# A change to a kernel

A Trainium2 kernel in raw Bass. Each change is traced through the code before it is run; then its result is given, and at the end why.

## The inputs

From the reference program:

~~~python
D_MODEL = 1024
BATCH = 1
SEQ = 512
DEPTH = 2
HEAD_DIM = 64
EPS = 1e-6
NEG_INF = -1e30
A_HEADS = 8
A_BRANCHES = ((128, 1), (512, 4), (2048, 16))
T5_BUCKETS = 32
T5_MAX_DIST = 1024
B_HEADS = 8
B_Q_RANK = 768
B_KV_RANK = 256
B_NOPE = 64
B_ROPE = 32
B_V = 64
ROPE_BASE = 10000.0
ATTN_BLOCK = 128
C_GROUPS = 8
C_GROUP_W = 64
C_CHUNK = 128
C_WIDTH = C_GROUPS * C_GROUP_W
D_HEADS = 8
GRID_W = 64
NA_ROWS = 8
NA_COLS = 16
FFN_HIDDEN = -(-8 * D_MODEL // (3 * 256)) * 256
A_WIDTH = A_HEADS * HEAD_DIM
D_WIDTH = D_HEADS * HEAD_DIM
EVEN_IN = 3 * A_WIDTH + B_Q_RANK + B_KV_RANK + B_ROPE
EVEN_MIX = A_WIDTH + B_HEADS * B_V
ODD_IN = 2 * C_WIDTH + 3 * D_WIDTH
ODD_MIX = C_WIDTH + D_WIDTH
N_EVEN = (DEPTH + 1) // 2
N_ODD = DEPTH // 2
DEPTH_2 = 1
HEAD_SIZE = 64
D_RWKV = D_MODEL
N_HEADS_RWKV = D_RWKV // HEAD_SIZE
DECAY_RANK = 64
AAA_RANK = 64
GATE_RANK = 128
VRES_RANK = 32
D_CONV = D_MODEL
CONV_WIDTH = 31
D_FF = 4 * D_MODEL
RMS_EPS = 1e-6
LN_EPS = 1e-5
DEPTH_3 = 1
def setup_inputs(seed=0):
    out = dict(first_inputs(seed))
    for name, value in second_inputs(seed + 1).items():
        if name != "x":
            out[name + "_2"] = value
    for name, value in third_inputs(seed + 2).items():
        if name != "x":
            out[name + "_3"] = value
    return out
def setup_inputs(seed=0):
    import zlib
    import numpy as np
    out = dict(_drawn_inputs(seed))
    spreads = {}
    factors = {'w_decay_up_2': 5.265,
     'k_k_2': 2.712,
     'gn_gain_2': 4.637,
     'gn_bias_2': 8.0,
     'conv_b_2': 8.0,
     'conv_ln_gain_2': 4.426,
     'conv_ln_bias_2': 8.0,
     'rel_bias_3': 6.65,
     'norm_mix_g_3': 3.576,
     'm_conv_w_3': 3.237,
     'm_conv_b_3': 200.0,
     'm_norm_g_3': 27.861,
     'da_lambda_3': 8.0,
     'da_norm_g_3': 25.915,
     'norm_ffn_g_3': 4.461,
     'ffn_conv_b_3': 4.79,
     'norm_ple_g_3': 200.0,
     'w_ple_gate_3': 28.744,
     'norm_final_g_3': 24.369,
     'p_3': 8.0,
     'w_ple_3': 8.0}
    for name, (base, spread) in spreads.items():
        noise = np.random.default_rng([zlib.crc32(name.encode()), seed]).standard_normal(out[name].shape)
        drawn = base * np.exp(spread * noise) if base else spread * noise
        out[name] = __import__('jax').numpy.asarray(drawn.astype(out[name].dtype))
    for name, factor in factors.items():
        out[name] = (out[name] * factor).astype(out[name].dtype)
    return out
~~~

## The kernel

This version passes the check below. Parts that the changes do not touch are left out, as marked.

~~~python
import math
from contextlib import ExitStack
import numpy as np
import concourse.bass as bass
from concourse import mybir
F32 = mybir.dt.float32
F32R = mybir.dt.float32r
ACT = mybir.ActivationFunctionType
ALU = mybir.AluOpType
AX = mybir.AxisListType.X
P = 128
S = 512
ST = S // P
D = 1024
DT = D // P
# ... lines 16 to 23 left out
NEG = -1e30
# ... lines 25 to 30 left out
        self.sem = ctx.enter_context(nc.semaphore(name))
        self.step, self.credit = step, credit
        self.base = credit * step
    def done(self, n):
        return (n + 1) * self.step + self.base
    def freed(self, n, depth):
        return (n + 1 - depth) * self.step + self.base
    def advance(self, n):
        self.base += n * self.step
# ... lines 40 to 50 left out
def constants():
# ... lines 52 to 57 left out
    out["c_logtimes"] = np.tile(np.where(times > 0, np.log(np.maximum(times, 1)), NEG).astype(f), (8, 1))
    out["c_causal_d"] = np.tile(np.where(d <= 0, 0, NEG).astype(f), (8, 1))
# ... lines 60 to 71 left out
    sq = [i == j, np.ones((P, P), bool), i + j == P - 1, same,
# ... lines 73 to 86 left out
NTOP = 4
# ... lines 88 to 98 left out
def build(nc, a, out, scratch, stop=None):
    top = ExitStack()
    with top:
        counts = []
        def sem(name, step=1, credit=0):
# ... lines 104 to 117 left out
        dve_took = sem("dve_took")
        act_half = sem("act_half")
        dve_half = sem("dve_half")
        loaded = sem("loaded", 16)
        vecs_here = sem("vecs_here", 16)
        bands_here = sem("bands_here", 16)
        padded = sem("padded", 16)
# ... lines 125 to 130 left out
        tail_sq = sem("tail_sq")
        tail_hi = sem("tail_hi")
        tail_sum = sem("tail_sum")
# ... lines 134 to 137 left out
        turned = sem("turned")
# ... lines 139 to 158 left out
        mq = {n: sem("mq_" + n, 16 if n == "table" else 1) for n in ("table", "sq", "sum", "lo", "stat", "root", "ready", "kpe")}
# ... lines 160 to 162 left out
        en = {n: sem("en_" + n) for n in ("turned", "p_t", "ple", "rounded", "cut", "stat", "root", "scaled", "sg", "sig", "xdone", "sq", "sum", "y", "col", "rcol",
                                          "out_act", "out_dve")}
        mx = {n: sem("mx_" + n, 16 if n in ("spilled", "back") else 1) for n in ("both", "stat", "root", "shaped", "hi", "lo", "rounded", "cut", "act", "dve", "glu", "prod", "own", "zsum", "mean",
# ... lines 166 to 184 left out
        sqsum, r_row = work[:, 2, :], work[:, 3, :]
        r_col = sb(top, "r_col", [P, ST])
        squares = sb(top, "squares", [P, NTOP, P])
# ... lines 188 to 193 left out
        bank = [top.enter_context(nc.psum_tensor(f"bank{i}", [P, S], F32)) for i in range(8)]
# ... lines 195 to 207 left out
        def plain(w, kt, c0, cols, k0=0):
# ... lines 209 to 214 left out
        def paired(w, n, width, second, c0=0):
# ... lines 216 to 224 left out
        def run_ahead(sp, g, used, between=None):
# ... lines 226 to 233 left out
        def tail_on_act(act, n, gain, both=None):
            act.wait_ge(dve_took.sem, dve_took.done(n))
            if n >= 3:
                act.wait_ge(tail_sum.sem, tail_sum.done(n - 3))
            if both:
                act.activation(work[:, n % 2, :] if n else both["one"], x[:, n, :], ACT.Square)
                act.activation(both["tmp"][n % 2] if n else sqsum, x[:, n, :], ACT.Square, scale=both["gain"](n)).then_inc(tail_sq.sem, 1)
            else:
                act.activation(work[:, n % 2, :] if n else sqsum, x[:, n, :], ACT.Square).then_inc(tail_sq.sem, 1)
            if gain:
                act.activation(h_hi[:, n, :], x[:, n, :], ACT.Copy, scale=gain(n)).then_inc(tail_hi.sem, 1)
        def tail_on_dve(dve, n, gain):
            dve.wait_ge(tail_hi.sem, tail_hi.done(n))
            dve.scalar_tensor_tensor(h_cut[:, n, :], x[:, n, :], gain(n), h_hi[:, n, :].bitcast(F32), ALU.mult, ALU.subtract)
        def tail_on_pool(pool, both=None):
            pool.wait_ge(tail_sq.sem, tail_sq.done(0))
            for n in range(1, DT):
                pool.wait_ge(tail_sq.sem, tail_sq.done(n))
                if both:
                    pool.tensor_tensor(both["one"], both["one"], work[:, n % 2, :], ALU.add)
                pool.tensor_tensor(sqsum, sqsum, both["tmp"][n % 2] if both else work[:, n % 2, :], ALU.add)
                pool.drain().then_inc(tail_sum.sem, 1)
        def tail_over(gain):
            tail_sq.advance(DT)
            tail_sum.advance(DT - 1)
            if gain:
                tail_hi.advance(DT)
        def root_on_act(act, eps_col=0):
            act.wait_ge(summed.sem, summed.done(0))
            act.activation(r_row, bank[7][:], ACT.Sqrt, bias=eps[:, eps_col:eps_col + 1], scale=1.0 / D)
            act.activation(r_col[:], bank[6][:, 0:ST], ACT.Sqrt, bias=eps[:, eps_col:eps_col + 1], scale=1.0 / D).then_inc(rooted.sem, 1)
        def sums_on_pe(pe, joined=False):
            if joined:
                pe.wait_ge(joined_sums.sem, joined_sums.done(0))
            nc.tensor.matmul(bank[7][:], ones, sqsum, start=True, stop=True)
            for t in range(ST):
                last = nc.tensor.matmul(bank[6][:, t:t + 1], sqsum[:, t * P:(t + 1) * P], ones[:, 0:1], start=True, stop=True)
            last.then_inc(summed.sem, 1)
        def project(g, lo, hi=None, src=None, cut_here=(), scalar=None, vector=None, kts=None, group=1, tiles=None, mode="ch", cols=None,
# ... lines 273 to 279 stand in the diff
            nxt = plan[g["at"] + 1] if g["at"] + 1 < len(plan) and g.get("ahead", True) else None
            cut_next = split and nxt is not None and nxt["split"] and not nxt["fresh"]
            if cut_next:
                nxt["precut"] = True
            fresh = split and not g.get("precut")
            cut_here = list(cut_here)
            kts = kts or (lambda j: (0, len(lo)))
# ... lines 287 to 295 left out
            for t, f, ms in ((act_took, scalar, scalar_tiles), (dve_took, vector, vector_tiles)):
# ... lines 297 to 311 left out
            def here(dve, j, i=None):
                slot = slot_of(j)
                dve.wait_ge(weights_here[slot].sem, weights_here[slot].done(g["dmas"] * (j // 2 + 1) - 1) + (0 if i is None else i * (16 * g["dmas"])))
            def pe_slab(pe, j, i=None):
# ... lines 316 to 333 left out
                for m, size in enumerate(sizes):
                    ps = bank[half[j] * 4 + m]
                    if rms and i is None and j == 1 and m == 2:
                        pe.wait_ge(rooted.sem, rooted.done(0))
                    if pe_wait:
                        pe_wait(pe, j, m)
                    order = k_order or range(nk)
                    for k in order:
# ... lines 342 to 344 left out
                        if mode_of(j) == "ch":
                            to, wc, ac = ps[0:size, :], slice(off, off + size), slice(0, None)
                        else:
                            to, wc, ac = ps[:, 0:width], slice(0, width), slice(m * P, (m + 1) * P)
                        if split:
                            parts = [(w_hi[:, k, wc], hi[k0 + k][:, ac]), (w_hi[:, k, wc], lo[k0 + k][:, ac]), (w[:, k, wc], hi[k0 + k][:, ac])]
                        else:
                            parts = [(w[:, k, wc], lo[k0 + k][:, ac])]
                        for q, (p_w, p_a) in enumerate(parts):
                            lhs, rhs = (p_w, p_a) if mode_of(j) == "ch" else (p_a, p_w)
# ... lines 355 to 361 stand in the diff
                if not final[j] or len(tiles(j)) < 3:
                    if at_two:
                        at_two()
                    at_two = None
                if not final[j]:
                    return
                add = 0 if i is None else i
                jj = j if i is None else i * 2 + j
                n_own = up_to[j]
                for m in range(len(tiles(j))):
                    if at_two and m == 2:
                        at_two()
                    if m in ms(j):
                        eng.wait_ge(tile_done.sem, tile_done.done(cum[j] + m) + add * 8)
                        ps = bank[half[j] * 4 + m]
                        last = f(eng, jj, m, ps, n_own if i is None else i * up_to[2] + n_own, j % 2)
                        if last is not None:
                            last.then_inc(t.sem, 1)
                        if tail and t is dve_took and n_own > 0:
                            tail_on_dve(eng, n_own - 1, tail)
# ... lines 382 to 416 left out
            def round_first(act):
                if fresh:
                    here(act, 0)
                    for part in slab_halves():
                        act.activation(ring_hi[:, s0, part], ring[:, s0, part], ACT.Copy).then_inc(rounded.sem, 1)
                for k in cut_here:
                    if outer and k >= 16:
                        act.wait_ge(tile_done.sem, tile_done.done(cum[2 * (k // 8 - 1)] - 1))
                    act.activation(hi[k], src[k], ACT.Copy).then_inc(rounded.sem, 1)
            def cut_tiles(dve, j):
                if j < n:
                    k0, nk = kts(j)
                    for k in range(k0, k0 + nk):
                        if k in cut_here and first_of[k] == j:
                            dve.wait_ge(rounded.sem, rounded.done(skip + cut_here.index(k)))
                            dve.tensor_tensor(lo[k], src[k], hi[k].bitcast(F32), ALU.subtract).then_inc(cut_acts.sem, 1)
# ... lines 433 to 437 left out
            def cut_and_take(dve):
# ... lines 439 to 443 left out
                if join is not None:
                    dve.scalar_tensor_tensor(sqsum, join, EPS, sqsum, ALU.mult, ALU.add).then_inc(joined_sums.sem, 1)
                if fresh:
                    for q, part in enumerate(slab_halves()):
                        dve.wait_ge(rounded.sem, rounded.done(q))
                        last = dve.tensor_tensor(ring_cut[:, s0, part], ring[:, s0, part], ring_hi[:, s0, part].bitcast(F32), ALU.subtract)
                    last.then_inc(cut.sem, 1)
# ... lines 451 to 456 stand in the diff
                    dve_first(dve)
                take(0)
                if dve_second:
                    dve_second(dve)
                if looped:
                    with dve.Fori(0, pairs) as i:
# ... lines 463 to 466 left out
                for j in range(2 + 2 * pairs if looped else 2, n):
# ... lines 468 to 470 left out
                    if dve_body:
                        dve_body(dve, j)
# ... lines 473 to 477 left out
                if tail:
                    tail_on_dve(dve, DT - 1, tail)
# ... lines 480 to 503 left out
            with nc.Block() as block:
# ... lines 505 to 548 left out
                if tail or pool_body or pool_tail:
                    @block.gpsimd
                    def _(pool):
                        if pool_body:
                            if rms:
                                pool.wait_ge(scaled.sem, scaled.done(0))
                            over_slabs(pool, lambda e, j, i=None: pool_body(e, j if i is None else i * 2 + j))
# ... lines 556 to 562 left out
            if split:
                rounded.advance(skip + len(cut_here))
                cut.advance(n)
                cut_acts.advance(len(cut_here))
            if rms:
                summed.advance(1)
                rooted.advance(1)
# ... lines 570 to 575 stand in the diff
                t.advance(up_to[n])
        def norm(src, n, gain, dst, eps_col=0, shift=None, tail=None):
            sq, root = h_hi_f, r_row
            with nc.Block() as block:
                @block.scalar
                def _(act):
                    for k in range(n):
                        act.activation(sq[:, k, :], src[:, k, :], ACT.Square).then_inc(squared.sem, 1)
# ... lines 584 to 590 left out
                def _(pe):
                    for k in range(n):
                        pe.wait_ge(squared.sem, squared.done(k))
                        last = nc.tensor.matmul(bank[0][:], ones, sq[:, k, :], start=k == 0, stop=k == n - 1)
                    last.then_inc(summed.sem, 1)
                @block.vector
                def _(dve):
# ... lines 598 to 600 left out
                    for k in range(n):
# ... lines 602 to 605 left out
                        if tail:
                            last.then_inc(dve_took.sem, 1)
# ... lines 608 to 621 left out
        def tok_to_ch(src, tiles, take, extra_act=None):
            with nc.Block() as block:
                @block.tensor
                def _(pe):
                    for k in range(tiles):
                        if k >= 4:
                            pe.wait_ge(dve_took.sem, dve_took.done(k - 4))
                        for t in range(ST):
                            last = nc.tensor.transpose(bank[k % 4][:, t * P:(t + 1) * P], src[:, t, k * P:(k + 1) * P], ident)
                        last.then_inc(turned.sem, 1)
                @block.vector
                def _(dve):
                    for k in range(tiles):
                        dve.wait_ge(turned.sem, turned.done(k))
                        take(dve, k, bank[k % 4]).then_inc(dve_took.sem, 1)
# ... lines 637 to 640 left out
        def load_stage(*pairs):
            with nc.Block() as block:
                @block.sync
                def _(sp):
                    for dst, src in pairs:
                        sp.dma_start(dst, src).then_inc(loaded.sem, 16)
# ... lines 647 to 674 left out
        def attention(pairs, rows, q_of, k_of, scale, v_of, vdim, store, band=None, ops=None, causal=False, wide=None, at=h, beneath=None, each_pair=None, act_extra=None, dve_extra=None):
            U, AHEAD = 8, 2
            with ExitStack() as ctx:
# ... lines 678 to 696 left out
                with nc.Block() as block:
# ... lines 698 to 732 left out
                    def _(dve):
# ... lines 734 to 742 left out
                        def peak(i, u):
# ... lines 744 to 750 left out
                            else:
                                dve.tensor_reduce(negmax[:, b:b + 1], sc_ps[u % 4][:], AX, ALU.max, negate=True).then_inc(maxed.sem, 1)
# ... lines 753 to 777 left out
                    def _(act):
                        def expo(i, u):
# ... lines 780 to 782 left out
                            act.activation(probs[:, u % 4, 0:keys(u)], biased[:, b, 0:keys(u)] if band is not None else sc_ps[u % 4][:], ACT.Exp,
                                           bias=negmax[:, b:b + 1], scale=1.0 if band is None else -1.0, accum_out=den[:, u:u + 1]).then_inc(exped.sem, 1)
# ... lines 785 to 821 left out
        def ev_words(c, cols=512):
# ... lines 823 to 831 left out
        def split_k(w, chunks, cols=1024):
# ... lines 833 to 876 left out
        def ple_words(sp, slot):
            return [sp.dma_start(slot[:, 0:ST * 256].rearrange("p (t c) -> p t c", t=ST), a["p_3"].rearrange("(t p) c -> p t c", p=P)),
                    sp.dma_start(slot[:, ST * 256:ST * 256 + 2 * D].rearrange("p (k c) -> p k c", k=2), a["w_ple_3"].rearrange("(k p) c -> p k c", p=P))]
# ... lines 880 to 886 left out
        def toeplitz_rows(band, table, hd):
            return band[:, hd, :], bass.AP(tensor=table.tensor, offset=hd * P * (2 * S - 1), ap=[[1, P], [1, BAND]])
        lay0 = ExitStack()
        q_a, q_a_cut = sb_both(lay0, "q_a", [P, 4, S])
        k_a_, v_a, v_b = (sb(lay0, n_, [P, 4, S]) for n_ in ("k_a0", "v_a", "v_b"))
        c_qkv, c_qkv_cut = sb_both(lay0, "c_qkv", [P, 8, S])
        c_hi_f, c_hi = sb_both(lay0, "c_hi", [P, 8, S])
        o_tok = c_hi_f[:, 0:4, :]
        q_b, k_b = h[0:96, :, :], h_hi_f[0:96, :, :]
        band_raw = ring[:].rearrange("p s c -> p (s c)")[:, 0:8 * BAND].rearrange("p (h j) -> p h j", h=8)
        band_a = pool_words[:, 0:8 * BAND].rearrange("p (h j) -> p h j", h=8)
        with ExitStack() as ctx:
            xtok = h[:].rearrange("p k s -> p (k s)").rearrange("p (t d) -> p t d", t=ST)
            flat_of = lambda t: t[:].rearrange("p k s -> p (k s)")
            onehot = flat_of(k_a_)[0:32, :].rearrange("p (n c) -> p n c", n=2)
# ... lines 902 to 916 stand in the diff
                    sp.dma_start(rpb[:, 48:79], a["od_rpb"].rearrange("h r c -> (h r) c")).then_inc(grid_stored.sem, 16)
                    sp.wait_ge(dve_half.sem, dve_half.done(3))
                    sp.dma_start(tab_a[:, 0, :], toep[:, 0, 0:2 * S - 1]).then_inc(rows_stored.sem, 16)
                    sp.dma_start(tab_d[:, 0, :], toep[0:4, 1, 0:2 * S - 1]).then_inc(stored.sem, 16)
                    sp.wait_ge(grid_stored.sem, grid_stored.done(0))
# ... lines 922 to 986 stand in the diff
            consts_made.advance(1)
            turned.advance(DT + 4)
            dve_took.advance(DT)
            dve_half.advance(4)
        def cut_beneath(g, tiles):
            slot = g["s0"]
            halves = [slice(0, SLAB // 2), slice(SLAB // 2, SLAB)]
            def on_act(act, i, u):
                if i == 2 and 2 <= u < 6:
                    src, lo, hi = tiles[u - 2]
                    act.activation(hi, src, ACT.Copy).then_inc(early_hi.sem, 1)
# ... lines 998 to 1002 left out
            def on_dve(dve, i, u):
                if i == 2 and 3 <= u < 7:
                    src, lo, hi = tiles[u - 3]
                    dve.wait_ge(early_hi.sem, early_hi.done(u - 3))
                    dve.tensor_tensor(lo, src, hi.bitcast(F32), ALU.subtract)
                if i == 3 and u in (2, 4):
                    part = halves[u // 2 - 1]
                    dve.wait_ge(early_hi.sem, early_hi.done(3 + u // 2))
                    last = dve.tensor_tensor(ring_cut[:, slot, part], ring[:, slot, part], ring_hi[:, slot, part].bitcast(F32), ALU.subtract)
# ... lines 1012 to 1021 left out
        def upright(band, heads, here, ops, add=None, raw=None):
# ... lines 1023 to 1025 left out
            with nc.Block() as block:
# ... lines 1027 to 1039 left out
                def _(dve):
                    for c in range(0, n, 2):
                        to, ps = write(dve, c)
                        if add is None:
                            dve.tensor_copy(to, ps).then_inc(dve_took.sem, 1)
                        else:
                            dve.tensor_tensor(*(v.rearrange("p (a c) -> p a c", c=64) for v in (to, ps)),
                                              add[:].unsqueeze(1).broadcast_to([P, width // 64, 64]), ALU.add).then_inc(dve_took.sem, 1)
# ... lines 1048 to 1065 left out
        def ending(gain):
# ... lines 1067 to 1083 left out
            with ExitStack() as ctx:
                p_t, ple, sg, otok = sb(ctx, "p_t", [P, 2, S]), sb(ctx, "ple", [P, DT, S]), sb(ctx, "sg3", [P, DT, S]), sb(ctx, "otok", [P, ST, D])
                sq_last = work[:, 0, :]
                with nc.Block() as block:
# ... lines 1088 to 1097 left out
                    def _(pe):
# ... lines 1099 to 1102 left out
                        for k in P_TILES:
                            for t in range(ST):
                                last = nc.tensor.transpose(tile_of(k)[:, t * P:(t + 1) * P], p_tok[:, t, k * P:(k + 1) * P], ident)
                            last.then_inc(en["turned"].sem, 1)
                        nc.tensor.matmul(bank[6][:], ones, sqsum, start=True, stop=True).then_inc(en["stat"].sem, 1)
# ... lines 1108 to 1147 left out
                    def _(act):
# ... lines 1149 to 1154 left out
                        act.activation(r_row, bank[6][:], ACT.Sqrt, bias=eps[:, 0:1], scale=1.0 / D).then_inc(en["root"].sem, 1)
# ... lines 1156 to 1158 left out
                        def after(n):
# ... lines 1160 to 1165 left out
                            act.activation(sq_last if n == DT - 1 else work[:, n % 2, :] if n else sqsum, x[:, n, :], ACT.Square).then_inc(en["sq"].sem, 1)
# ... lines 1167 to 1175 left out
                        act.activation(r_col[:], bank[7][:, 0:ST], ACT.Sqrt, bias=eps[:, 0:1], scale=1.0 / D).then_inc(en["rcol"].sem, 1)
# ... lines 1177 to 1222 left out
        def heads_to_channels(t, ss, factor, take, first=None, then=None):
            with nc.Block() as block:
# ... lines 1225 to 1237 left out
                def _(dve):
# ... lines 1239 to 1246 left out
                    for k in (0, 2):
# ... lines 1248 to 1250 left out
                        last.then_inc(dve_half.sem, 1)
                    for k in range(4):
                        dve.wait_ge(turned.sem, turned.done(k))
# ... lines 1254 to 1257 left out
                def _(pe):
                    for k in range(4):
# ... lines 1260 to 1263 left out
                        last.then_inc(turned.sem, 1)
# ... lines 1265 to 1411 left out
        def rwkv(rkv, a_t, ld, gate):
# ... lines 1413 to 1419 left out
            with ExitStack() as ctx:
# ... lines 1421 to 1442 left out
                heads = [slice(0, 64), slice(64, 128)]
# ... lines 1444 to 1478 left out
                with nc.Block() as block:
                    @block.tensor
                    def _(pe):
# ... lines 1482 to 1508 left out
                        def turned(to, src):
# ... lines 1510 to 1592 left out
                    def _(dve):
# ... lines 1594 to 1640 left out
                        for T in range(TURNS + 1):
# ... lines 1642 to 1702 left out
                            if not new:
                                def split_half(n):
                                    dve.wait_ge(early_hi.sem, early_hi.done(n))
                                    part = halves[n]
# ... lines 1707 to 1903 left out
        def mixing_front(z, gl, rkv, lo, keep, r_final, ld, a_t):
# ... lines 1905 to 1958 left out
            with nc.Block() as block:
# ... lines 1960 to 2024 left out
                        act.activation(tmp[k % 2] if k else total, z[:, k, :], ACT.Square).then_inc(mx["sq"].sem, 1)
# ... lines 2026 to 2076 left out
                def _(dve):
# ... lines 2078 to 2119 left out
                    for k in range(DT + 1):
                        if k < DT:
                            dve.scalar_tensor_tensor(h[:, k, :], x[:, k, :], gain_fm[:, k:k + 1], r_both, ALU.mult, ALU.mult).then_inc(mx["shaped"].sem, 1)
                        if k > 0:
                            until(dve, "hi", k - 1)
                            dve.scalar_tensor_tensor(h_cut[:, k - 1, :], h[:, k - 1, :], mod[:, k - 1:k], h_hi[:, k - 1, :].bitcast(F32),
                                                     ALU.add, ALU.subtract).then_inc(mx["lo"].sem, 1)
# ... lines 2127 to 2131 left out
                    for k in range(DT):
                        dve.scalar_tensor_tensor(x[:, k, :], x[:, k, :], vec("final1", k), r_final, ALU.mult, ALU.mult).then_inc(mx["xr"].sem, 1)
                    for q, (sl, m, kind, t) in enumerate(tiles):
                        ps = bank[q % BANKS]
                        if sl == NS:
# ... lines 2137 to 2141 left out
                            if kind == "g":
                                tile_here(dve, q)
                                until(dve, "act", act_of[first[NS - 1] + 3])
                                dve.tensor_tensor(gl[:, t, :], gl[:, t, :], ps[:], ALU.mult).then_inc(mx["dve"].sem, 1)
# ... lines 2146 to 2150 left out
                        if kind == "glu" and m >= 2:
                            n = 2 * t + m - 2
                            until(dve, "act", act_of[q])
                            dve.tensor_tensor(gl[:, n, :], bank[(q - 2) % BANKS][:], gl[:, n, :], ALU.mult).then_inc(mx["dve"].sem, 1)
                            ready.append(n)
                            spare[0] -= COST["glu"]
                        elif kind in ("rkv", "lo"):
# ... lines 2158 to 2163 left out
                            dve.scalar_tensor_tensor(to, ps[:], keep[:, n:n + 1], to, ALU.mult, ALU.add).then_inc(mx["dve"].sem, 1)
                            if kind == "lo" and m == 1:
                                dve.drain().then_inc(mx["lo_in"].sem, 1)
# ... lines 2167 to 2172 left out
                        if q == MEAN_AT - 1:
# ... lines 2174 to 2178 left out
                            last.then_inc(mx["zsum"].sem, 1)
                            until(dve, "mean", 0)
                            for k in range(DT):
                                dve.tensor_tensor(z[:, k, :], z[:, k, :], row, ALU.subtract).then_inc(mx["centered"].sem, 1)
# ... lines 2183 to 2186 left out
                def _(pool):
# ... lines 2188 to 2193 left out
                    pool.drain().then_inc(mx["partsum"].sem, 1)
                    until(pool, "sq", 0)
                    for k in range(1, DT):
                        until(pool, "sq", k)
                        pool.tensor_tensor(total, total, tmp[k % 2], ALU.add)
                        pool.drain().then_inc(mx["sqsum"].sem, 1)
# ... lines 2200 to 2207 left out
        def gated_ffn(g_gu, g_down, tail, with_modulation=False):
            with ExitStack() as ctx:
# ... lines 2210 to 2216 left out
                def silu(act, j):
                    for m in range(2):
                        act.wait_ge(dve_took.sem, dve_took.done(j * 4 + m))
# ... lines 2220 to 2224 left out
                early = cut_early(hidden, hidden_cut, hidden_hi, lambda act: act.wait_ge(dve_took.sem, dve_took.done(15)))
# ... lines 2226 to 2259 left out
                project(g_gu, hcut, hhi, rms=True, vector=gate_and_mul, act_body=gu_act, pool_body=gu_pool, early=early,
                        sp_body=gu_sp, pe_body=gu_pe, pe_wait=gu_pe_wait, dve_body=gu_dve, sp_last=lambda sp: fetch(sp, GU - 2))
# ... lines 2262 to 2286 left out
                def both_squares(act):
                    for n in range(DT):
                        act.wait_ge(dve_took.sem, dve_took.done(n))
# ... lines 2290 to 2292 left out
                        act.activation(ada_w[:, n % 2, :] if n else sum_fx, x[:, n, :], ACT.Square, scale=vec("final1", n)).then_inc(both_sq.sem, 1)
# ... lines 2294 to 2300 left out
                down_background(g_down, hidden, hidden_cut, hidden_hi,
                                dict(sp_body=down_sp, act_body=down_act, pool_body=down_pool, pe_body=down_pe, pe_wait=down_pe_wait, dve_body=down_dve,
# ... lines 2303 to 2309 left out
        with lay0:
            with ExitStack() as ctx:
# ... lines 2312 to 2318 left out
                def swapped_columns(dve, j, words):
# ... lines 2320 to 2352 left out
                def c_on_act(act, j):
                    if j in (1, 2):
                        for k in range(4 * j - 4, 4 * j):
                            act.wait_ge(dve_took.sem, dve_took.done(k))
# ... lines 2357 to 2359 left out
                            act.activation(ssq[:, k // 6, :] if k in (0, 6) else work[:, k % 2, :], c_qkv[:, k, :], ACT.Square).then_inc(mq["sq"].sem, 1)
# ... lines 2361 to 2368 left out
                def c_on_pool(pool, j):
# ... lines 2370 to 2374 left out
                def c_on_dve(dve, j):
                    if j in (2, 3):
                        for k in range(4 * j - 8, 4 * j - 4):
                            until(dve, "sq", k)
                            dve.scalar_tensor_tensor(c_qkv_cut[:, k, :], c_qkv[:, k, :], c_gain(k), c_hi[:, k, :].bitcast(F32), ALU.mult, ALU.subtract).then_inc(mq["lo"].sem, 1)
# ... lines 2380 to 2404 left out
                def roots_read(pe, j, m):
                    if j == 6 and m == 1:
                        until(pe, "root", 0)
                def rows_gone(eng):
                    eng.wait_ge(rows_stored.sem, rows_stored.done(0))
                    eng.wait_ge(stored.sem, stored.done(1))
                def table_here(sp, j):
# ... lines 2412 to 2422 stand in the diff
                    mq[name].advance(n)
            def to_o_tok(dve, i, u, ps, r):
                return dve.tensor_scalar(o_tok[:, u // 2, (i * 2 + u % 2) * HD:(i * 2 + u % 2 + 1) * HD], ps[:, 0:HD], r, None, ALU.mult)
            def bands_in(sp):
                for hd in range(8):
                    sp.dma_start(*toeplitz_rows(band_raw, tab_a, hd)).then_inc(bands_a.sem, 16)
# ... lines 2429 to 2431 left out
            attention(4, 96, lambda i: q_b[:, 2 * i:2 * i + 2, :], lambda i: k_b[:, 2 * i:2 * i + 2, :], 96 ** -0.5,
                      lambda i, u, t: v_b[:, t, (i * 2 + u % 2) * HD:(i * 2 + u % 2 + 1) * HD], HD, to_o_tok, wide=(q_b_hi, k_b_hi, h_cut, h_hi), at=c_qkv,
                      beneath=bands_in)
            tok_to_ch(o_tok, 4, lambda dve, k, ps: dve.tensor_copy(c_hi_f[:, 4 + k, :], ps[:]))
# ... lines 2436 to 2440 left out
            cut_act, cut_dve, cut_over = cut_beneath(g_ev_out, [(c_hi_f[:, k, :], c_hi[:, k, :], c_qkv_cut[:, k, :]) for k in range(4, 8)])
# ... lines 2442 to 2447 left out
            project(g_ev_out, [b[:, k, :] for b, n in ((q_a_cut, 0), (c_hi, 4)) for k in range(n, n + 4)], [c_qkv_cut[:, k, :] for k in range(8)],
                    src=[b[:, k, :] for b, n in ((q_a, 0), (c_hi_f, 4)) for k in range(n, n + 4)],
                    cut_here=range(4), k_order=[4, 5, 6, 7, 0, 1, 2, 3], vector=add_to_x, tail=lambda k: vec("norm_ffn0", k))
        gated_ffn(g_gu0, g_down0, lambda k: vec("norm_mix1", k))
        with ExitStack() as lay1:
# ... lines 2453 to 2460 left out
            with ExitStack() as ctx:
# ... lines 2462 to 2521 left out
                def mix_and_turn(pe):
                    pe.wait_ge(dve_took.sem, dve_took.done(7))
# ... lines 2524 to 2530 left out
                    for k in range(4):
                        for t in range(ST):
                            last = nc.tensor.transpose(bank[k][:, t * P:(t + 1) * P], o_tok[:, t, k * P:(k + 1) * P], ident)
                        last.then_inc(mg["turned"].sem, 1)
# ... lines 2535 to 2548 left out
                project(g_od_in, hcut, hhi, rms=True, scalar=keep_od, scalar_tiles=lambda j: () if j in (2, 3) else (0, 1, 2, 3),
                        vector=lambda dve, j, m, ps, n, s: dve.tensor_tensor((q_d, k_d)[j - 2][:, m, :], ps[:], r_row, ALU.mult),
                        vector_tiles=lambda j: (0, 1, 2, 3) if j in (2, 3) else (), mode=lambda j: "ch" if j in (2, 3) else "tok", cols=lambda j: 512,
                        sp_body=words_here, sp_last=lambda sp: bands_of(sp, early_heads), sp_end=late_bands, pe_body=turn_weights, pe_wait=weights_taken,
                        act_body=gating_on_act, dve_body=gating_on_dve, pe_tail=mix_and_turn, dve_tail=gate, act_tail=turned_out)
# ... lines 2554 to 2574 left out
        with ExitStack() as blk2:
            with ExitStack() as lay2:
# ... lines 2577 to 2586 left out
                def x_back(sp, j):
                    if j == 1:
                        for k in range(DT):
                            sp.dma_start(x[:, k, :], spill(k)).then_inc(mx["back"].sem, 16)
                def add_modulated(dve, j, m, ps, n, s):
                    if n == 0:
                        dve.wait_ge(mx["back"].sem, mx["back"].done(DT - 1))
                    return dve.scalar_tensor_tensor(x[:, n, :], ps[:], mod[:, 16 + n:17 + n], x[:, n, :], ALU.mult, ALU.add)
                project(g_out2, [rkv_cut[:, k, :] for k in range(DT)] + [z_cut[:, k, :] for k in range(DT)], [rkv_cut[:, DT + k, :] for k in range(2 * DT)],
                        src=[rkv[:, k, :] for k in range(DT)] + [z[:, k, :] for k in range(DT)], cut_here=range(2 * DT), kts=g_out2["kts"], group=2,
# ... lines 2597 to 2617 left out
        with ExitStack() as lay3:
            (hm, hm_cut), (hd_t, hd_cut) = sb_both(lay3, "hm", [P, MH, S]), sb_both(lay3, "hd", [P, MH, S])
            r_keep = sb(lay3, "r_keep", [P, S])
            with ExitStack() as mid:
# ... lines 2622 to 2624 left out
                with ExitStack() as ctx:
# ... lines 2626 to 2658 left out
                    def prepare_on_act(act, j):
# ... lines 2660 to 2671 left out
                        if j == 5:
                            act.wait_ge(dve_took.sem, dve_took.done(11))
# ... lines 2674 to 2841 left out
            project(g_gates3, hcut + [b[:, k, :] for b in (hm_cut, hd_cut) for k in range(4)], hhi + [branch_hi[:, k, :] for k in range(DT)],
                    src=[None] * DT + branches, cut_here=range(DT, 2 * DT), kts=g_gates3["kts"], vector=gate_or_join, act_body=gate3, dve_body=final_x)
# ... lines 2844 to 2929 left out
~~~

## The check

Each version is built for the chip and then run in the instruction-level simulator with its race detector on. The run must end, and the outputs must be finite and agree with the reference within bounds. A version can fail by a data race, a semaphore race, a deadlock, NaN or inf, wrong values, a read of memory that it has not written, or a refusal by the build. The simulator fills memory that was never written with NaN and refuses most reads of bytes that still belong to an earlier tile.

## Change 1, to the kernel above

~~~diff
--- before.py
+++ after.py
@@ -273,7 +273,7 @@
                     looped=False, scalar_tiles=(0, 1, 2, 3), vector_tiles=(0, 1, 2, 3), outer=False, rms=False, tail=None, act_body=None,
                     pool_body=None, early=None, late_from=DT, sp_body=None, pe_body=None, pe_wait=None, dve_body=None, sp_last=None,
                     act_tail=None, pool_tail=None, join=None, both=None, dve_first=None, dve_second=None, slab_pre=None, pe_tail=None, dve_tail=None,
-                    sp_end=None, k_order=None):
+                    sp_end=None, k_order=None, add_squares=None):
             split = hi is not None
             assert split == g["split"]
             n, s0 = g["n"], g["s0"]
@@ -355,7 +355,9 @@
                             last = nc.tensor.matmul(to, lhs, rhs, start=st and q == 0, stop=sp_ and q == len(parts) - 1)
                     off += size
                     last.then_inc(tile_done.sem, 1)
-                    if rms and i is None and j == 0 and m == 1:
+                    if rms and i is None and j == 0 and m == (2 if add_squares else 1):
+                        if add_squares:
+                            pe.wait_ge(tail_sum.sem, tail_sum.done(0))
                         sums_on_pe(pe, join is not None)
             def taker(eng, taking, j, i=None, at_two=None):
                 t, f, ms, up_to = taking
@@ -451,6 +453,8 @@
                 cut_tiles(dve, 0)
                 cut_slab(dve, 1)
                 cut_tiles(dve, 1)
+                if add_squares:
+                    add_squares(dve)
                 if rms:
                     reciprocals(dve)
                 if dve_first:
@@ -570,6 +574,8 @@
                 scaled.advance(1)
             if join is not None:
                 joined_sums.advance(1)
+            if add_squares:
+                tail_sum.advance(1)
             if tail:
                 tail_over(tail)
             for t, _, _, up_to in takers:
@@ -902,15 +908,21 @@
             mask8, toep = (flat_of(t)[0:8, :].rearrange("p (n c) -> p n c", n=2) for t in (v_a, v_b))
             rpb, table = q_a[0:120, 0, 0:127], q_a[0:32, 1, 0:16]
             gain0 = lambda k: vec("norm_mix0", k)
-            sq = [c_hi_f[:, k, :] for k in range(DT)]
             halves = [slice(0, SLAB // 2), slice(SLAB // 2, SLAB)]
             with nc.Block() as block:
                 @block.sync
                 def _(sp):
-                    for dst, src in ((xtok, a["x"].rearrange("(t p) d -> p t d", p=P)),
-                                     (squares[:], a["c_squares"][:, 0:NTOP * P].rearrange("p (n q) -> p n q", n=NTOP))):
+                    half_x = [slice(0, D // 2), slice(D // 2, D)]
+                    x_of = lambda part: a["x"][:, part].rearrange("(t p) d -> p t d", p=P)
+                    for dst, src in ((squares[:], a["c_squares"][:, 0:NTOP * P].rearrange("p (n q) -> p n q", n=NTOP)),
+                                     (xtok[:, :, half_x[0]], x_of(half_x[0]))):
                         sp.dma_start(dst, src).then_inc(loaded.sem, 16)
                     sp.dma_start(vecs[:], a["vecs"]).then_inc(vecs_here.sem, 16)
+                    sp.dma_start(xtok[:, :, half_x[1]], x_of(half_x[1])).then_inc(mx["back"].sem, 16)
+                    for dst, src in ((table[:, 0:8], a["t5_bias"]), (table[:, 8:12], a["rel_bias_3"]),
+                                     (onehot[:, 0, :], a["c_onehot_a"]), (onehot[:, 1, :], a["c_onehot_d"]),
+                                     (mask8[:, 0, :], a["c_logtimes"]), (mask8[:, 1, :], a["c_causal_d"])):
+                        sp.dma_start(dst, src).then_inc(padded.sem, 16)
                     for j in range(2):
                         issue(sp, g_ev_in, j, (0, j))
                     sp.wait_ge(consts_made.sem, consts_made.done(0))
@@ -922,65 +934,59 @@
                     sp.dma_start(grid_rows.rearrange("h (r c) -> (h r) c", c=127), rpb).then_inc(stored.sem, 16)
                 @block.tensor
                 def _(pe):
-                    pe.wait_ge(padded.sem, padded.done(5))
-                    for n, (c0, heads) in enumerate(((0, 8), (0, 8), (8, 4), (8, 4))):
-                        nc.tensor.matmul(bank[4 + n][0:heads, :], table[:, c0:c0 + heads], onehot[:, n // 2, n % 2 * S:n % 2 * S + S],
-                                         start=True, stop=True).then_inc(turned.sem, 1)
                     pe.wait_ge(loaded.sem, loaded.done(1))
                     for k in range(DT):
-                        if k >= 4:
-                            pe.wait_ge(dve_half.sem, dve_half.done(k - 4))
+                        if k == 4:
+                            pe.wait_ge(mx["back"].sem, mx["back"].done(0))
                         for t in range(ST):
                             last = nc.tensor.transpose(bank[k][:, t * P:(t + 1) * P], xtok[:, t, k * P:(k + 1) * P], ident)
                         last.then_inc(turned.sem, 1)
+                    pe.wait_ge(padded.sem, padded.done(5))
+                    for n, (c0, heads) in enumerate(((0, 8), (0, 8), (8, 4), (8, 4))):
+                        pe.wait_ge(dve_took.sem, dve_took.done(n))
+                        nc.tensor.matmul(bank[n][0:heads, :], table[:, c0:c0 + heads], onehot[:, n // 2, n % 2 * S:n % 2 * S + S],
+                                         start=True, stop=True).then_inc(turned.sem, 1)
                 @block.vector
                 def _(dve):
-                    dve.wait_ge(padded.sem, padded.done(5))
+                    dve.wait_ge(vecs_here.sem, vecs_here.done(0))
+                    for k in range(DT):
+                        dve.wait_ge(turned.sem, turned.done(k))
+                        dve.tensor_copy(x[:, k, :], bank[k][:]).then_inc(dve_took.sem, 1)
+                        if k >= 2:
+                            tail_on_dve(dve, k - 2, gain0)
+                    for k in (DT - 2, DT - 1):
+                        tail_on_dve(dve, k, gain0)
                     for n, heads in enumerate((8, 8, 4, 4)):
-                        dve.wait_ge(turned.sem, turned.done(n))
+                        dve.wait_ge(turned.sem, turned.done(DT + n))
                         cols = slice(n % 2 * S, n % 2 * S + S)
-                        dve.tensor_tensor(toep[0:heads, n // 2, cols], bank[4 + n][0:heads, :], mask8[0:heads, n // 2, cols],
+                        dve.tensor_tensor(toep[0:heads, n // 2, cols], bank[n][0:heads, :], mask8[0:heads, n // 2, cols],
                                           ALU.add).then_inc(dve_half.sem, 1)
-                    for k in range(DT):
-                        dve.wait_ge(turned.sem, turned.done(4 + k))
-                        dve.tensor_copy(x[:, k, :], bank[k][:]).then_inc(dve_took.sem, 1)
-                    dve.wait_ge(vecs_here.sem, vecs_here.done(0))
-                    dve.drain()
-                    for k in range(DT):
-                        tail_on_dve(dve, k, gain0)
                     for n, part in enumerate(halves):
                         dve.wait_ge(early_hi.sem, early_hi.done(n))
                         last = dve.tensor_tensor(ring_cut[:, 0, part], ring[:, 0, part], ring_hi[:, 0, part].bitcast(F32), ALU.subtract)
                     last.then_inc(cut.sem, 1)
                 @block.scalar
                 def _(act):
-                    for dst, src in ((table[:, 0:8], a["t5_bias"]), (table[:, 8:12], a["rel_bias_3"]),
-                                     (onehot[:, 0, :], a["c_onehot_a"]), (onehot[:, 1, :], a["c_onehot_d"]),
-                                     (mask8[:, 0, :], a["c_logtimes"]), (mask8[:, 1, :], a["c_causal_d"])):
-                        act.dma_start(dst, src).then_inc(padded.sem, 16)
                     act.wait_ge(vecs_here.sem, vecs_here.done(0))
                     for k in range(DT):
                         act.wait_ge(dve_took.sem, dve_took.done(k))
                         act.activation(h_hi[:, k, :], x[:, k, :], ACT.Copy, scale=gain0(k)).then_inc(tail_hi.sem, 1)
+                    for k in range(DT):
+                        act.activation(c_hi_f[:, k, :], x[:, k, :], ACT.Square)
                     act.wait_ge(weights_here[0].sem, weights_here[0].done(g_ev_in["dmas"] - 1))
                     for part in halves:
                         act.activation(ring_hi[:, 0, part], ring[:, 0, part], ACT.Copy).then_inc(early_hi.sem, 1)
-                    for k in range(DT):
-                        act.activation(sq[k], x[:, k, :], ACT.Square).then_inc(tail_sq.sem, 1)
                 @block.gpsimd
                 def _(pool):
                     for c, v in enumerate((EPS, LN_EPS, GN_EPS, EPS * EPS)):
                         pool.memset(eps[:, c:c + 1], v)
                     pool.memset(rpb, 0.0).then_inc(consts_made.sem, 1)
-                    for k in range(1, DT):
-                        pool.wait_ge(tail_sq.sem, tail_sq.done(k))
-                        pool.tensor_tensor(sqsum, sqsum if k > 1 else sq[0], sq[k], ALU.add)
-                        pool.drain().then_inc(tail_sum.sem, 1)
             assert g_ev_in["s0"] == 0
             g_ev_in["precut"] = True
-            tail_over(gain0)
+            tail_hi.advance(DT)
             early_hi.advance(2)
             loaded.advance(2)
+            mx["back"].advance(1)
             vecs_here.advance(1)
             padded.advance(6)
             grid_stored.advance(1)
@@ -2412,11 +2418,14 @@
                     if j == 1:
                         rows_gone(sp)
                         sp.dma_start(cs[:], a["c_turn"]).then_inc(mq["table"].sem, 16)
+                def sum_squares(dve):
+                    dve.tensor_reduce(sqsum, c_hi_f[:].rearrange("p k s -> p s k"), AX, ALU.add)
+                    dve.drain().then_inc(tail_sum.sem, 1)
                 project(g_ev_in, hcut + [c_qkv_cut[:, k, :] for k in range(DT)], hhi + [c_hi[:, k, :] for k in range(DT)], rms=True, kts=g_ev_in["kts"],
                         vector=take_ev, vector_tiles=lambda j: () if j in (5, 8) else (0, 1, 2, 3), scalar=keep_v,
                         scalar_tiles=lambda j: (0, 1, 2, 3) if j in (5, 8) else (), tiles=lambda j: [64] if j == 4 else [P] * 4,
                         mode=lambda j: "tok" if j in (5, 8) else "ch", cols=lambda j: 64 if j == 4 else 512, sp_body=table_here, pe_body=c_on_pe,
-                        pe_wait=roots_read, act_body=c_on_act, dve_body=c_on_dve, pool_body=c_on_pool, slab_pre=swapped_columns)
+                        pe_wait=roots_read, act_body=c_on_act, dve_body=c_on_dve, pool_body=c_on_pool, slab_pre=swapped_columns, add_squares=sum_squares)
                 rows_stored.advance(1)
                 stored.advance(2)
                 for name, n in dict(table=1, sq=DT, sum=6, lo=DT, stat=1, root=1, ready=1, kpe=1).items():
~~~

### Trace

Step 1. Hunks in order.
- `project` gains `add_squares`.
- In `pe_slab`, `sums_on_pe` moves from m=1 to m=2 of slab 0 and gains a wait on `tail_sum` when `add_squares` is set. It touches banks 6 and 7 and `sqsum`.
- In `cut_and_take`, `add_squares(dve)` runs before `reciprocals`.
- After the block, `tail_sum.advance(1)`.
- In the input block's sync queue, x comes as two column halves (`loaded`, then `mx["back"]`). The six small tables move here from the scalar queue, still on `padded`.
- PE: the eight transposes come first, into banks 0 to 7. The four table matmuls follow, into banks 0 to 3.
- DVE: copies interleave with `tail_on_dve(dve, k - 2, gain0)`, the drain is gone, and the `toep` adds come after the `tail_on_dve` calls.
- ACT: squares go to `c_hi_f` with no increment. The Pool adds are removed. `tail_over(gain0)` becomes `tail_hi.advance(DT)` plus `mx["back"].advance(1)`.
- `sum_squares` reduces `c_hi_f` into `sqsum` on DVE and is passed to `project`.

Step 2. The new wait in `pe_slab`: can it hang? DVE reaches `add_squares` after `cut_slab(dve, 1)` and `cut_tiles(dve, 1)`, whose visible waits are on ACT roundings. Then `dve.drain().then_inc(tail_sum.sem, 1)` fires. PE at j=0, m=2 waits `tail_sum.done(0)`, which is 1 above the base, then raises `summed`. ACT raises `rooted`, and DVE's `reciprocals` follow. DVE does not need slab 0's takes before the increment, so no cycle shows. The body of `cut_slab` is left out. Slab 0 fills the half that `half[j] * 4 + m` names, and PE waits `rooted` at j=1, m=2, which is bank 6 if that slab has the upper half. That wait covers ACT's read of bank 6.

Step 3. Counts. The input block no longer raises `tail_sum` or `tail_sq`, and neither is advanced there. `project` raises `tail_sum` once and advances it by one. `tail_hi` gets eight increments and advances by DT. `turned` gets 8 + 4 and still advances by DT + 4. `dve_took` gets 8 and `dve_half` gets 4, both unchanged. `mx["back"]` gets 16 and advances one step of 16. All agree.

Step 4. DMA waits. `loaded.done(1)` is 32, the full count of both the squares and the first half of x. `padded.done(5)` is 96, the full count of all six tables. `mx["back"].done(0)` is 16 from a single DMA. The Trainium skill's DMA page on the increment of 16 says only the full count means the data landed, and each of these waits for the full count. DVE reads `mask8` after `turned.done(DT + n)`, which PE raises after its `padded` wait, so that read is ordered.

Step 5. PSUM reuse. Matmul n writes bank n after `dve_took.done(n)`, raised by the copy out of that bank. DVE then reads bank n after `turned.done(8 + n)`. No bank conflict is found.

Step 6. Squares. ACT reads `x[:, k, :]` after its own waits through `dve_took.done(7)`. It writes `c_hi_f` before the two `early_hi` increments, and DVE waits for both before the block ends. The next reader is `sum_squares` in the following block. `c_on_act` does not reach its squares until j=1, where it waits `dve_took.done(0)` and later, and those takes follow the reduction on DVE. The reduce input is [P, 512, 8] with the last axis reduced, and its output is [P, 512] in SBUF, which is legal.

Step 7. The removed `dve.drain()`: does `tail_on_dve` read a stale x? It waits `tail_hi.done(k)`. ACT raises that only after `dve_took.done(k)`, the completion of the copy. The read of x is therefore ordered without the drain.

Step 8. The write in `tail_on_dve` goes to `h_cut[:, n, :]`. What lives there? `xtok = h[:].rearrange("p k s -> p (k s)").rearrange("p (t d) -> p t d", t=ST)` is h's memory. The allocation of `h_cut` is left out, but its uses settle the relation. `sb_both` takes one name and returns a pair such as `q_a, q_a_cut` and `c_hi_f, c_hi`. In the `g_ev_out` project the source `q_a` is cut into `q_a_cut`, and the attention call has `q_b` in h, `k_b` in `h_hi_f`, and `wide=(q_b_hi, k_b_hi, h_cut, h_hi)`: k's remainder goes over k's own buffer, so q's goes over h. `h_cut` is the second view of h.

Step 9. Addresses in elements per partition: `h_cut[:, 0, :]` is 0..511. `xtok[:, 0, k*128:(k+1)*128]` is k*128..k*128+127 for t=0, so tiles k=0..3 read 0..511. `h_cut[:, 1, :]` is 512..1023, which is t=0 of tiles k=4..7. `h_cut[:, 2, :]` is 1024..1535, t=1 of tiles 0..3.

Step 10. Trip k=2 on DVE: it waits `turned.done(2)`, copies bank 2, and calls `tail_on_dve(dve, 0, gain0)`, which waits `tail_hi.done(0)`. That comes from ACT after `dve_took.done(0)`. Nothing here depends on the transposes of tile 3. PE's tile 3 reads `xtok[:, 0, 384:512]`, elements 384..511, inside the range DVE writes. PE's transposes wait for nothing from DVE. The two accesses are unordered.

Step 11. Trip k=3: DVE waits `turned.done(3)` and `tail_hi.done(1)`, then writes 512..1023. PE reads those elements in tiles 4..7, after `mx["back"]`. The second x DMA writes `xtok[:, 0, 512:1024]`, exactly the same elements. `turned.done(3)` is raised before PE waits for that DMA, so the DVE write is unordered both with the DMA's write and with PE's later reads. A middle trip, k=5, writes `h_cut[:, 3, :]`, elements 1536..2047. PE's tiles 6 and 7 still read t=1 there. Only the last two calls, for n=6 and 7, follow every transpose. The earlier order made the first cut follow all eight copies, hence all transposes; the new loop drops that.

Step 12. Forecast. The waits, counts, banks and the deferred sum close. The cuts written into h while its `xtok` view is still being filled and transposed do not. With the race detector on, the unordered DVE write against PE reads, and against the second x DMA, is met in the first block on any schedule. Wrong values would only come after it. The residual doubt is that the line allocating `h_cut` is unprinted. A data race is expected.

Verdict before the run: it fails with a data race (chance of passing: 6 in 100).

### Result

The version failed with a data race.

~~~text
RaceCondition: Single-core race (core 0)
WRITE(h_cut_72) without proper synchronization with prior op READ(h_73) which is PE instruction #13, but this WRITE is only synchronized with PE instructions through #12.
Prior Instruction I-140 :  PE Matmult out=[dt.float32@bank3_set:[[512, 128], [1, 128]]] in=[dt.float32@squares_82_set:[[512, 128], [1, 128]], dt.float32@h_73_set+384:[[4096, 128], [1, 128]]] start_tensor_calc=True stop_tensor_calc=True is_transpose=True tile_size=(128, 128) tile_position=(0, 0) 
Current Instruction I-180 : DVE TensorScalarPtr wait:S[tail_hi]>=1 out=[dt.float32r@h_cut_72_set:[[4096, 128], [1, 512]]] in=[dt.float32@x_71_set:[[4096, 128], [1, 512]], dt.float32@vecs_83_set:[[746, 128], [1, 1]], dt.float32@h_hi_cut_74_set:[[4096, 128], [1, 512]]] op0=AluOpType.mult reverse0=False op1=AluOpType.subtract reverse1=False apply_transpose=False is_tensor_scalar_addr=False is_scalar_tensor_tensor=True is_tensor_tensor_scan=False negate_second_output=False 
Prior Instruction Traceback:
  File 
~~~

## Trying a fix

Step 10 found it: the WRITE of `h_cut_72` is its cut of tile 0, released by `tail_hi`>=1, and the READ `h_73`+384 into bank3 is its transpose of tile 3. By step 9's ranges, even cuts need tiles 0..3 turned, odd cuts all eight.

~~~diff
--- before.py
+++ after.py
@@ -953,7 +953,7 @@
                         dve.wait_ge(turned.sem, turned.done(k))
                         dve.tensor_copy(x[:, k, :], bank[k][:]).then_inc(dve_took.sem, 1)
-                        if k >= 2:
-                            tail_on_dve(dve, k - 2, gain0)
-                    for k in (DT - 2, DT - 1):
+                        if k >= 4:
+                            tail_on_dve(dve, 2 * (k - 4), gain0)
+                    for k in range(1, DT, 2):
                         tail_on_dve(dve, k, gain0)
                     for n, heads in enumerate((8, 8, 4, 4)):
~~~

Trips 4 to 7 cut tiles 0, 2, 4, 6 after `turned.done(4)`, past every read of those bytes and past the second x DMA; the odd cuts follow `turned.done(7)`. Each awaited `tail_hi` rests on an earlier copy, so no cycle forms, and no count changes. The remaining risk is a second fault that the race hid, likely in the left-out order of ACT's root and slab rounding against the new `tail_sum` wait. Chance of passing: 82 in 100.

The patched version passed the check.

The pass confirms the two-group order in the simulator, and no second fault appeared; the patched version was not run on a chip. It cures the fault: the bytes are still shared, but each cut follows their last read. It gives up the cuts in trips 2 and 3 and leaves four after the copies. Cutting only after all eight copies would also be safe, but would interleave no cut with them. The forecast's risk in ACT's order guessed at left-out lines.

## Why change 1 failed

A write that reuses a buffer through one view has to follow every earlier write to the same bytes, and every read of their old contents, through another view. The Trainium skill's architecture page says that engines run in parallel unless a semaphore orders them. Before the change, all eight copies, and so all transposes, came before the first `tail_on_dve`.

On a chip (not run), PE could transpose cut values, or the late half of x could overwrite a finished cut. Both corrupt data, though timing may hide the named pair.

The trace in hindsight. The forecast of a data race was right. Steps 8 to 10 decided it and hold.

Step 11 is false in "Only the last two calls, for n=6 and 7, follow every transpose". At k=7 the call for n=5 comes after `turned.done(7)`, so three calls, n=5, 6 and 7, follow them all. The finding does not depend on it.

Step 8 inferred the aliasing because the allocation is left out; the reported race settles it. Step 2 left the body of `cut_slab` open, and the pass of the patched version, which keeps the deferred sum, shows no hang there. The second fault in step 11, against the x DMA, was not reported. The patched version has no such race: the odd cuts, which alone share bytes with that DMA, come after `turned.done(7)`, and PE waits for the DMA before tile 4.

To carry over. When cuts are interleaved with the copies of a staged input, check for each early write which later tiles and DMAs still use those bytes through another view, and which wait covers them.
